# A change to a kernel

A Trainium2 kernel in raw Bass. Each change is traced through the code before it is run; then its result is given, and at the end why.

## The inputs

From the reference program:

~~~python
D_MODEL = 1024
BATCH = 1
SEQ = 1024
DEPTH = 1
DEC_BATCH = 8
DEC_SEQ = 4
PAST_LEN = 8192
PAGE_SIZE = 128
GROUP_DIM = 64
W_A = 6 * GROUP_DIM
W_B = 4 * GROUP_DIM
W_C = 6 * GROUP_DIM
D_MIX = W_A + W_B + W_C
D_IN = 2 * W_A + W_B + 3 * W_C
CONV_A_WIDTH = 31
CONV_A_HIST = CONV_A_WIDTH - 1
POOL_WINDOWS = (2, 4, 8, 16)
POOL_GROUP = W_B // len(POOL_WINDOWS)
POOL_HIST = max(POOL_WINDOWS) - 1
CONV_C_WIDTH = 3
CONV_C_HIST = CONV_C_WIDTH - 1
N_EXPERT_GROUPS = 4
EXPERTS_PER_GROUP = 4
N_EXPERTS = N_EXPERT_GROUPS * EXPERTS_PER_GROUP
TOP_K = 2
D_EXPERT = 512
LN_EPS = 1e-5
DEEPNORM_ALPHA = (2 * DEPTH) ** 0.25
DEEPNORM_BETA = (8 * DEPTH) ** -0.25
kernel_name = 'hybrid_conv_pool_shortconv_hiermoe_step'
_drawn_inputs = setup_inputs
def setup_inputs(seed: int = 0) -> dict:
    key = jax.random.key(seed)
    ks = jax.random.split(key, 32)
    f = jnp.float32
    nrm = lambda k, shape, s: jax.random.normal(k, shape, f) * s
    L = DEPTH
    return {
        'x_prompt': nrm(ks[0], (BATCH, SEQ, D_MODEL), 1.0),
        'x_sample': nrm(ks[1], (DEC_BATCH, DEC_SEQ, D_MODEL), 1.0),
        'state_conv_a': nrm(ks[2], (L, DEC_BATCH, CONV_A_HIST, W_A), 0.5),
        'state_pool_b': nrm(ks[3], (L, DEC_BATCH, POOL_HIST, W_B), 1.0),
        'state_conv_c': nrm(ks[4], (L, DEC_BATCH, CONV_C_HIST, W_C), 0.5),
        'w_in': nrm(ks[5], (L, D_MODEL, D_IN), D_MODEL ** -0.5),
        'b_in': nrm(ks[6], (L, D_IN), 0.02),
        'conv_a_w': nrm(ks[7], (L, CONV_A_WIDTH, W_A), CONV_A_WIDTH ** -0.5),
        'conv_a_b': nrm(ks[8], (L, W_A), 0.02),
        'ln_a_g': 1.0 + nrm(ks[9], (L, W_A), 0.02),
        'ln_a_b': nrm(ks[10], (L, W_A), 0.02),
        'w_pool': nrm(ks[11], (L, len(POOL_WINDOWS), POOL_GROUP, POOL_GROUP), POOL_GROUP ** -0.5),
        'pool_scale': 1.0 + nrm(ks[12], (L, W_B), 0.1),
        'conv_c_w': nrm(ks[13], (L, CONV_C_WIDTH, W_C), CONV_C_WIDTH ** -0.5),
        'w_out': nrm(ks[14], (L, D_MIX, D_MODEL), DEEPNORM_BETA * D_MIX ** -0.5),
        'b_out': nrm(ks[15], (L, D_MODEL), 0.02),
        'ln1_g': 1.0 + nrm(ks[16], (L, D_MODEL), 0.02),
        'ln1_b': nrm(ks[17], (L, D_MODEL), 0.02),
        'w_router_group': nrm(ks[18], (L, D_MODEL, N_EXPERT_GROUPS), D_MODEL ** -0.5),
        'b_router_group': nrm(ks[19], (L, N_EXPERT_GROUPS), 0.01),
        'w_router_expert': nrm(ks[20], (L, D_MODEL, N_EXPERTS), D_MODEL ** -0.5),
        'b_router_expert': nrm(ks[21], (L, N_EXPERTS), 0.01),
        'w_gate': nrm(ks[22], (L, N_EXPERTS, D_MODEL, D_EXPERT), D_MODEL ** -0.5),
        'w_up': nrm(ks[23], (L, N_EXPERTS, D_MODEL, D_EXPERT), D_MODEL ** -0.5),
        'w_down': nrm(ks[24], (L, N_EXPERTS, D_EXPERT, D_MODEL), DEEPNORM_BETA * D_EXPERT ** -0.5),
        'ln2_g': 1.0 + nrm(ks[25], (L, D_MODEL), 0.02),
        'ln2_b': nrm(ks[26], (L, D_MODEL), 0.02),
    }
def setup_inputs(seed=0):
    import zlib
    import numpy as np
    out = dict(_drawn_inputs(seed))
    spreads = {}
    factors = {'conv_a_b': 4.577,
     'ln_a_g': 20.035,
     'ln_a_b': 41.254,
     'b_out': 11.719,
     'b_router_group': 22.072,
     'b_router_expert': 20.41,
     'ln2_g': 21.992,
     'ln2_b': 21.958,
     'pool_scale': 3.786,
     'state_conv_c': 2.714}
    for name, (base, spread) in spreads.items():
        noise = np.random.default_rng([zlib.crc32(name.encode()), seed]).standard_normal(out[name].shape)
        drawn = base * np.exp(spread * noise) if base else spread * noise
        out[name] = __import__('jax').numpy.asarray(drawn.astype(out[name].dtype))
    for name, factor in factors.items():
        out[name] = (out[name] * factor).astype(out[name].dtype)
    return out
~~~

## The kernel

This version passes the check below. Parts that the changes do not touch are left out, as marked.

~~~python
from contextlib import ExitStack
import concourse.bass as bass
from concourse import mybir
F32 = mybir.dt.float32
F32R = mybir.dt.float32r
BF16 = mybir.dt.bfloat16
I32 = mybir.dt.int32
U32 = mybir.dt.uint32
ALU = mybir.AluOpType
ACT = mybir.ActivationFunctionType
AX = mybir.AxisListType.X
ds = bass.ds
P = 128
D = 1024
SEQ, DECB, DECT = 1024, 8, 4
NS = DECB * DECT
TOK = SEQ + NS
KD = D // P
NT = (TOK + P - 1) // P
# ... lines 20 to 28 left out
NG, EPG = 4, 4
NE = NG * EPG
F = 512
# ... lines 32 to 34 left out
MAXT = (2 * TOK + NE * (P - 1)) // P
# ... lines 36 to 55 left out
def build(nc, x_prompt, x_sample, st_a, st_b, st_c, w_in, b_in, conv_a_w, conv_a_b, ln_a_g, ln_a_b,
# ... lines 57 to 62 left out
    yp, ys = y_p[0], y_s.rearrange("b t d -> (b t) d")
    with ExitStack() as ctx:
# ... lines 65 to 67 left out
        def S(name):
            if name not in sems:
                sems[name] = ctx.enter_context(nc.semaphore(name))
            return sems[name]
# ... lines 72 to 79 left out
        NTI = sb("NTI", [P, 2 * NE], I32)
# ... lines 81 to 90 left out
        wrt = const(KD * (NG + NE))
        brt = const(NG + NE)
# ... lines 93 to 146 left out
        OHB = mx(2 * NT * NE).rearrange("p (k i e) -> p k i e", k=2, i=NT)
        OH1, OH2 = (OHB[:, k].rearrange("p i (g j) -> p i g j", g=NG) for k in range(2))
        prod = mx(NT * NE).rearrange("p (i g j) -> p i g j", i=NT, g=NG)
        Mb = mx(NT * NE // 2).bitcast(BF16).rearrange("p (i e) -> p i e", i=NT)
        ntf, inc, exc, ci, ci2 = (mx(NE) for _ in range(5))
# ... lines 152 to 167 left out
        scat, scat_s = (mx(1).bitcast(U32) for _ in range(2))
# ... lines 169 to 171 left out
        xg, yrow, hid = F2[:, 0:D], F2[:, TOK:TOK + D], F2[:, 2 * TOK:2 * TOK + F]
# ... lines 173 to 182 left out
        prods = [(mix[:, 5 + c], F2[:, TOK:2 * TOK], mix[:, 6 + c] if c < CC - 1 else gs) for c in range(CC)]
        PER_A, PER_B = P // LAS, P // LBS
        squares = F2[:, 3 * TOK:4 * TOK].rearrange("p (c t) -> p c t", c=CA)
        sample_prod = mix[:, 7, 0:DECT * DECB * TAPS].rearrange("p (t b j) -> p t b j", t=DECT, b=DECB)
        vec_rows = MIX[:, 0:2 * P].rearrange("p (s n) -> p s n", s=2)
        hist_a = MIX[:, 2 * P:2 * P + 2 * WA].rearrange("p (s n) -> p s n", s=2)
        hist_b = MIX[:, 2 * P + 2 * WA:2 * P + 2 * WA + WB]
        hist_c = MIX[:, 2 * P + 2 * WA + WB:2 * P + 3 * WA + WB]
        jobs = ([(f"m{g}", "centred", 3 * (g + 1)) for g in range(3)]
                + [("a0", "state_out_a", 1), ("a1", "state_out_a", 2), ("v0", "stdev_a", 1),
                   ("a2", "state_out_a", 3), ("a3", "state_out_a", 4), ("v1", "stdev_a", 2),
                   ("c0", "state_out_bc", 1), ("c1", "state_out_bc", 2), ("v2", "stdev_a", 3),
                   ("p00", "pool_out", 1), ("p10", "pool_out", 2), ("b01", "state_out_bc", 4), ("b2", "state_out_bc", 5)]
                + [(f"p{c}{g}", "pool_out", CB * g + c + 1) for g in range(1, 3) for c in range(CB)])
        job_no = {name: j for j, (name, _, _) in enumerate(jobs)}
        MB = {name: 6 + j % 2 for j, (name, _, _) in enumerate(jobs)}
        def misc_ready(eng, name):
            eng.wait_ge(S("misc_done"), job_no[name] + 1)
        def conv_steps(eng, c):
            eng.wait_ge(S("gate_mul"), 2 * (c + 1))
            w_all = pcA[:, c::CA].rearrange("p (o j) -> p o j", o=1).to_broadcast((P, DECB, TAPS))
            if c > 0:
                eng.wait_ge(S("sample_conv"), 2 * c)
            for t in range(DECT):
                eng.tensor_tensor(sample_prod[:, t], aS[:, c, :, t:t + TAPS], w_all, ALU.mult
                                  ).then_inc(S("sample_taps"), 1)
            sem, base = S("conv_taps"), 2 * TAPS * c
            accs = (bank(6), bank(7))
            outs = (mix[:, c, 0:512], mix[:, c, 512:SEQ])
            for j in range(TAPS):
                w = pcA[:, j * CA + c:j * CA + c + 1]
                ins_ = (aP[:, c, j:j + 512], aP[:, c, j + 512:j + SEQ])
                for h in range(2):
                    if j == 0:
                        if c > 0:
                            eng.wait_ge(sem, base - 1 + h)
                        ins = eng.tensor_scalar(accs[h], ins_[h], w, pcol(COL_CB + c), ALU.mult, ALU.add)
                    else:
                        eng.wait_ge(sem, base + 2 * (j - 1) + h + 1)
                        ins = eng.scalar_tensor_tensor(accs[h] if j < TAPS - 1 else outs[h], ins_[h], w, accs[h],
                                                       ALU.mult, ALU.add)
                    ins.then_inc(sem, 1)
                    if j == 1 and h == 1:
                        tail = mix[:, c, SEQ:]
                        eng.wait_ge(S("sample_taps"), DECT * (c + 1))
                        eng.tensor_reduce(tail.rearrange("p (b t) -> p t b", b=DECB), sample_prod, AX, ALU.add
                                          ).then_inc(S("sample_conv"), 1)
                    if j == 2 and h == 1:
                        eng.wait_ge(S("sample_conv"), 2 * c + 1)
# ... lines 232 to 239 stand in the diff
            return (xg if NORMS[k] == NT else x1c[NORMS[k]])[0:norm_rows(k)]
        def normed(k):
            b = 2 if k % 2 == 0 else 0
            return PS[0:norm_rows(k), b:b + 2, :].rearrange("p b n -> p (b n)")
        def x_bank(i):
            return 2 + 2 * (i % 3)
        def group_of(i):
            return (i * P + rows_of(i) - 1) // GRP
        N_U, N_C, N_BG = 2 * CA, 2 * CA + CB, 2 * CA + CB + 2 * CC
        def wait_lo(eng, e, u):
            eng.wait_ge(S("unit_lo"), 6 * e + u + 1)
        def lo_unit(eng, e, u):
            _h, l = unit_parts(u)
            eng.wait_ge(S("unit_hi"), 6 * e + u + 1)
            eng.tensor_tensor(by_row(u, l), raw_rows(u), by_row(u, unit_parts(u)[0].bitcast(F32)), ALU.subtract
                              ).then_inc(S("unit_lo"), 1)
        def unit_parts(u):
            if u < 4:
                return wo[:, 0, 2 * u:2 * u + 2, :], wo[:, 1, 2 * u:2 * u + 2, :]
            return wd[:, 0, 2 * (u - 4):2 * (u - 3), :], wd[:, 1, 2 * (u - 4):2 * (u - 3), :]
        def unit_raw(u):
            return unit[u].rearrange("p (k n) -> p k n", k=2)
        def raw_rows(u):
            if u < 4:
                return unit[u].rearrange("p (s k f) -> p k s f", s=2, k=2)
            return unit_raw(u)
        def by_row(u, part):
            return part.rearrange("p k (s f) -> p k s f", s=2) if u < 4 else part
        def first_last(eng, e):
            return [eng.value_load(NTI[0:1, ds(e + h * NE, 1)], min_val=0, max_val=MAXT - 1) for h in range(2)]
        def expert_tiles(eng, tile):
            eng.wait_ge(S("counts_ready"), 2)
            def one(e, splits):
                first, last = first_last(eng, e)
                with eng.If(first < last):
                    with eng.Fori(first, last) as t:
                        tile(t, e, False)
                tile(last, e, splits)
            with eng.Fori(0, NE - 1) as e:
                one(e, True)
            one(NE - 1, None)
        def load_unit(sp, e, u):
            if u < 4:
                for h, w in enumerate((w_gate, w_up)):
                    src = w[0, ds(e, 1)].rearrange("a (p k) f -> p (a k) f", p=P)[:, 2 * u:2 * u + 2, :]
                    sp.dma_start(unit[u][:, h * D:(h + 1) * D].rearrange("p (k f) -> p k f", k=2), src
                                 ).then_inc(S(f"unit_raw{u}"), 16)
            else:
                v = u - 4
# ... lines 289 to 301 left out
        def _(sp):
# ... lines 303 to 360 left out
            misc_ready(sp, "b2")
            load_wo(2)
            sp.wait_ge(S("tap_products"), CC)
            load_wo(3)
            sp.wait_ge(S("state_out_bc"), 5)
            for b in range(DECB):
                r = (b % PER_B) * LBS + DECT
                sp.dma_start(nb_s[0, b], out_b[r:r + HB, b // PER_B, :]).then_inc(S("state_stored_bc"), 16)
            sp.dma_start(nb_p[0, 0], out_b[0:HB, 2, :]).then_inc(S("state_stored_bc"), 16)
            sp.wait_ge(S("win_lo"), NCH)
            sp.wait_ge(S("state_stored_a"), 16 * DECB)
            sp.wait_ge(S("state_stored_bc"), 16 * (2 * DECB + 3))
            for dst, src in ((bc_bo, b_out), (bc_g1, ln1_g), (bc_b1, ln1_b)):
                sp.dma_start(dst, src[0:1, :].to_broadcast((P, D))).then_inc(S("ln1_rows"), 16)
            misc_ready(sp, "v2")
            sp.wait_ge(S("ln_a_norm"), 9)
            load_t(0)
            sp.wait_ge(S("short_conv"), 2 * CC)
            load_t(1)
            load_t(2)
            for i in range(NT):
                sp.wait_ge(S("x1_ready"), i + 1)
                M = rows_of(i)
                sp.dma_start(x1_dram[i * P:i * P + M, :], trow[(i + 2) % 3][0:M]).then_inc(S("x1_stored"), 16)
                sp.dma_start(acc_dram[i * P:i * P + M, :], trow[(i + 2) % 3][0:M]).then_inc(S("sum_stored"), 16)
                if i == 0:
                    sp.dma_start(x1_dram[TOK:TOK + P, :], trow[2]).then_inc(S("pad_stored"), 16)
                    sp.dma_start(acc_dram[TOK:TOK + P, :], trow[2]).then_inc(S("pad_stored"), 16)
                    sp.wait_ge(S("pad_stored"), 32)
                if i + 3 < NT:
                    sp.wait_ge(S("x1_stored"), 16 * (i + 1))
                    sp.wait_ge(S("sum_stored"), 16 * (i + 1))
                    sp.wait_ge(S("x1_turned"), i + 1)
                    load_t(i + 3)
                if i == 0:
                    for u in range(4):
                        sp.wait_ge(S("wo_lo"), u + 1)
                        load_unit(sp, 0, u)
            sp.wait_ge(S("mix_lo"), NT)
            for u in (4, 5):
                load_unit(sp, 0, u)
            def load_expert(e):
                for u in range(6):
                    wait_lo(sp, e - 1, u)
                    load_unit(sp, e, u)
            load_expert(1)
            with sp.Fori(2, NE) as e:
                load_expert(e)
            for u in range(6):
                wait_lo(sp, NE - 1, u)
# ... lines 411 to 426 stand in the diff
            def then(ins):
                pool.wait_ge(own.sem, own(ins))
            own(pool.memset(ident, 0.0))
            own(pool.memset(ones, 1.0))
            own(pool.memset(TRI[:, :, :], 1.0))
            own(pool.memset(wpool, 0.0))
            own(pool.memset(epsc, EPS))
            for a, hist in ((aP, HA), (bP, HB), (cP, HC)):
                own(pool.memset(a[:, :, 0:hist], 0.0))
            own(pool.iota(tpos, [[1, HB + 1]], base=1, channel_multiplier=0, allow_small_or_imprecise_dtypes=True))
            pool.wait_ge(own.sem, own.n)
            pool.affine_select(out=ident, in_=ident, compare_op=ALU.not_equal, fill=1.0, base=0,
                               pattern=[[-1, P]], channel_multiplier=1).then_inc(S("ident_ready"), 1)
            pool.affine_select(out=TRI[:, 0, :], in_=TRI[:, 0, :], compare_op=ALU.is_gt, fill=0.0, base=0,
                               pattern=[[1, P]], channel_multiplier=-1).then_inc(S("ident_ready"), 1)
            def win_lo(n, q):
                pool.wait_ge(S("win_hi"), n + 1)
                pool.tensor_tensor(win[:, q, 1], wraw[q].rearrange("p (k m) -> p k m", k=KD),
                                   win[:, q, 0].bitcast(F32), ALU.subtract).then_inc(S("win_lo"), 1)
            def gate_mul(m, n, P_, S_, c, hist):
                pool.wait_ge(S("projected"), n)
                pool.wait_ge(S("history_in"), 4)
                p_, s_ = P_[:, ds(c, 1), hist:hist + SEQ], S_[:, ds(c, 1), :, hist:hist + DECT]
                pool.tensor_tensor(p_, p_, gs[:, 0:SEQ].rearrange("p (a t) -> p a t", a=1), ALU.mult
                                   ).then_inc(S("gate_mul"), 1)
                pool.tensor_tensor(s_, s_, gs[:, SEQ:].rearrange("p (a b t) -> p a b t", a=1, b=DECB), ALU.mult
                                   ).then_inc(S("gate_mul"), 1)
            win_lo(0, 0)
            win_lo(1, 1)
            for g in range(4):
                h = 64 * (g % 2)
                pool.dma_start(wpool[h:h + 64, (g // 2) * P + h:(g // 2) * P + h + 64], w_pool[0, g]
                               ).then_inc(S("wpool_in"), 16)
            pool.dma_start(wrt.rearrange("p (k c) -> p k c", k=KD)[:, :, 0:NG],
                           w_rg[0].rearrange("(k p) c -> p k c", p=P)).then_inc(S("router_in"), 16)
            pool.dma_start(wrt.rearrange("p (k c) -> p k c", k=KD)[:, :, NG:NG + NE],
                           w_re[0].rearrange("(k p) c -> p k c", p=P)).then_inc(S("router_in"), 16)
            pool.dma_start(brt[:, 0:NG], b_rg[0:1, :].to_broadcast((P, NG))).then_inc(S("router_in"), 16)
            pool.dma_start(brt[:, NG:], b_re[0:1, :].to_broadcast((P, NE))).then_inc(S("router_in"), 16)
            with pool.Fori(0, CA) as c:
                win_lo(2 * c + 2, 0)
                gate_mul(c, 2 * c + 2, aP, aS, c, HA)
                win_lo(2 * c + 3, 1)
            sums = Tally(S("window_sums"))
            t, u = wsum_p, wsum_s
            def window_sum(c, i):
                lo, step = 2 ** (i + 1) - 1, 2 ** i
                a = bP[:, c] if i == 0 else t[(i - 1) % 2]
                b = bS[:, c] if i == 0 else u[(i - 1) % 2]
                if i > 0:
                    pool.wait_ge(sums.sem, sums.n)
                sums(pool.tensor_tensor(t[i % 2][:, lo:LB], a[:, lo:LB], a[:, lo - step:LB - step], ALU.add))
                sums(pool.tensor_tensor(u[i % 2][:, :, lo:LBS], b[:, :, lo:LBS], b[:, :, lo - step:LBS - step],
                                        ALU.add))
# ... lines 481 to 494 left out
            def short_conv(c):
                o, p1, p2 = prods[c]
                pool.wait_ge(S("tap_products"), c + 1)
                pool.tensor_tensor(o, o, p1, ALU.add).then_inc(S("short_conv"), 1)
                pool.wait_ge(S("short_conv"), 2 * c + 1)
                pool.tensor_tensor(o, o, p2, ALU.add).then_inc(S("short_conv"), 1)
# ... lines 501 to 532 left out
                               allow_small_or_imprecise_dtypes=True))
            pool.memset(epso, EPS / ALPHA ** 2).then_inc(S("tail_eps"), 1)
            pool.memset(carrier[:, 1:2], 0.0).then_inc(S("y_copied"), 1)
            pool.wait_ge(S("y_copied"), 1)
            pool.wait_ge(S("pad_stored"), 32)
            pool.wait_ge(S("sum_stored"), 16 * NT)
            pool.dma_start(first_dram, carrier[:, 1:2]).then_inc(S("y_stored"), 16)
            def index(t):
                pool.tensor_copy(idxc, table[:, ds(t, 1)]).then_inc(S("index_copied"), 1)
            def gather(t):
                pool.wait_ge(S("index_copied"), t + 1)
                pool.tensor_tensor(carrier[:, 0:1], epsc, epsc, ALU.add)
                pool.indirect_dma_start(xg, None, x1_dram, bass.IndirectOffsetOnAxis(ap=idxc, axis=0),
                                        bounds_check=TOK - 1, oob_is_err=False
                                        ).then_inc(S("rows_in"), 16)
            pool.wait_ge(S("table_ready"), 1)
            index(0)
            pool.wait_ge(S("x1_stored"), 16 * NT)
            gather(0)
            pool.wait_ge(S("rows_in"), 16)
            index(1)
            pool.wait_ge(S("xe_turned"), 1)
            gather(1)
            pool.wait_ge(S("rows_in"), 32)
            index(2)
            def finish_last(t):
                pool.wait_ge(S("y_stored"), 16 * t + 16)
                pool.tensor_copy(scat, table[:, ds(t, 1)]).then_inc(S("scatter_index"), 1)
                pool.wait_ge(S("scatter_index"), t + 1)
                pool.tensor_tensor(carrier[:, 2:3], epsc, epsc, ALU.add).then_inc(S("sums_ready"), 1)
                pool.wait_ge(S("rows_in"), 16 * t + 32)
                pool.tensor_tensor(carrier[:, 3:4], epsc, epsc, ALU.add)
                pool.indirect_dma_start(xg, None, acc_dram, bass.IndirectOffsetOnAxis(ap=scat, axis=0),
                                        bounds_check=TOK - 1, oob_is_err=False
                                        ).then_inc(S("last_rows"), 16)
                pool.tensor_copy(scat_s, table_s[:, ds(t, 1)]).then_inc(S("sample_index"), 1)
            def tile(t, e, last):
                if last is None:
                    finish_last(t)
                    return
                pool.wait_ge(S("xe_turned"), t + 2)
                gather(t + 2)
                pool.wait_ge(S("y_stored"), 16 * t + 16)
                pool.tensor_copy(scat, table[:, ds(t, 1)]).then_inc(S("scatter_index"), 1)
                pool.wait_ge(S("scatter_index"), t + 1)
                pool.wait_ge(S("y_copied"), t + 2)
                pool.tensor_tensor(carrier[:, 3:4], epsc, epsc, ALU.add)
                pool.indirect_dma_start(acc_dram, bass.IndirectOffsetOnAxis(ap=scat, axis=0), yrow, None,
                                        compute_op=ALU.add).then_inc(S("y_stored"), 16)
# ... lines 582 to 601 stand in the diff
                act.wait_ge(S(f"win_raw{q}"), 16 * ((n - q) // 2 + 1) if isinstance(n, int) else (n - q) * 8 + 16)
                act.activation(win[:, q, 0], wraw[q].rearrange("p (k m) -> p k m", k=KD), ACT.Copy
                               ).then_inc(S("win_hi"), 1)
            win_hi(0, 0)
            def x_hi(i, M):
                act.wait_ge(S("x_turned"), i + 1)
                for h in range(2):
                    act.activation(xT[:, 0, 4 * h:4 * h + 4, ds(i * P, M)],
                                   bank(x_bank(i) + h).rearrange("p (k m) -> p k m", k=4)[:, :, 0:M], ACT.Copy
                                   ).then_inc(S("x_hi"), 1)
            for i in range(NT):
                x_hi(i, rows_of(i))
            win_hi(1, 1)
            def evacuate(n, q, col_, func, dst_p, dst_s):
                act.wait_ge(S("multiplied"), n + 1)
                b = pcol(col_)
                for g in range(2):
                    act.activation(dst_p(g * GRP, GRP), bank(3 * q + g, GRP), func, bias=b)
                act.activation(dst_p(2 * GRP, LASTP), bank(3 * q + 2, LASTP), func, bias=b)
                act.activation(dst_s, bank(3 * q + 2, GRP)[:, LASTP:].rearrange("p (b t) -> p b t", b=DECB),
                               func, bias=b).then_inc(S("projected"), 1)
            def to_ext(n, q, col_, P_, S_, c, hist, func=ACT.Identity):
                evacuate(n, q, col_, func,
                         lambda a, m: P_[:, ds(c, 1), hist + a:hist + a + m].rearrange("p a t -> p (a t)"),
                         S_[:, ds(c, 1), :, hist:hist + DECT].rearrange("p a b t -> p (a b) t"))
            def to_gs(n, q, col_, func):
                evacuate(n, q, col_, func, lambda a, m: gs[:, a:a + m],
                         gs[:, SEQ:].rearrange("p (b t) -> p b t", b=DECB))
            act.wait_ge(S("vectors_ready"), 2)
            def gated(c):
                to_ext(2 * c, 0, BLK_VAL + c, aP, aS, c, HA)
                win_hi(2 * c + 2, 0)
                if not (isinstance(c, int) and c == 0):
                    act.wait_ge(S("gate_mul"), 2 * c)
                to_gs(2 * c + 1, 1, BLK_GATE + c, ACT.Sigmoid)
                win_hi(2 * c + 3, 1)
            gated(0)
            with act.Fori(1, CA) as c:
                gated(c)
            for q in range(CB):
                to_ext(N_U + q, q, BLK_U + q, bP, bS, q, HB)
                win_hi(N_U + q + 2, q)
            def window_scale(c):
                act.wait_ge(S("window_sums"), 4 if c == 0 else 12)
                m = mix[:, CA + c]
                for h in range(2):
                    r = slice(64 * h, 64 * h + 64)
                    w = winv[r, c:c + 1]
                    act.activation(m[r, HB + 1:SEQ], wsum_p[h][r, 2 * HB + 1:LB], ACT.Copy, scale=w)
# ... lines 651 to 760 left out
                               ACT.Copy).then_inc(S("x1T_ready"), 1)
            def hi_unit(e, u):
                h, _l = unit_parts(u)
                act.wait_ge(S(f"unit_raw{u}"), (32 if u < 4 else 16) * (e + 1))
                act.activation(by_row(u, h), raw_rows(u), ACT.Copy).then_inc(S("unit_hi"), 1)
            for i in range(NT):
                M = rows_of(i)
                if i + 2 < NT:
                    act.wait_ge(S("out_multiplied"), i + 1)
                    mix_hi(i + 2)
                if i == NT - 1:
                    act.wait_ge(S("out_multiplied"), NT)
                    hi_unit(0, 0)
                act.wait_ge(S("stats1"), i + 1)
                act.activation(sd[i % 2][0:M], mv[i % 2][0:M, 1:2], ACT.Sqrt, bias=epsc[0:M]).then_inc(S("stdev1"), 1)
                if i == NT - 1:
                    turn_copy(i - 1)
                act.wait_ge(S("norm1"), 2 * (i + 1))
                r = trow[(i + 2) % 3][0:M]
                act.activation(r, r, ACT.Identity, bias=nmr[i % 2][0:M], scale=rstd[i % 2][0:M]
                               ).then_inc(S("x1_normed"), 1)
                if 0 < i < NT - 1:
                    turn_copy(i - 1)
            for u in (1, 2):
                hi_unit(0, u)
            turn_copy(NT - 1)
            hi_unit(0, 3)
            act.wait_ge(S("logits_less"), 1)
            act.activation(g36[4], g36[3], ACT.Exp).then_inc(S("exps"), 1)
            act.wait_ge(S("logits_less"), 2)
            act.activation(g9[5], g9[4], ACT.Exp).then_inc(S("exps"), 1)
            for u in (4, 5):
                hi_unit(0, u)
            def xe_hi(t):
                act.wait_ge(S("xe_turned"), t + 1)
                act.activation(xe[:, 0], PS[:, 2:4, :].rearrange("p b (k m) -> p (b k) m", k=4), ACT.Copy
                               ).then_inc(S("xe_hi"), 1)
            for h, sem in enumerate(("half_turned", "xe_turned")):
                act.wait_ge(S(sem), 1)
                act.activation(xe[:, 0, 4 * h:4 * h + 4], bank(2 + h).rearrange("p (k m) -> p k m", k=4), ACT.Copy
                               ).then_inc(S("half_hi" if h == 0 else "xe_hi"), 1)
            def y_copy(t):
                act.wait_ge(S("unit_used"), 6 * t + 6)
                act.wait_ge(S("y_stored"), 16 * t + 16)
                act.wait_ge(S("gates_ready"), 1)
                act.activation(yrow, PS[:, 5:7, :].rearrange("p b n -> p (b n)"), ACT.Copy,
                               scale=gates[:, ds(t, 1)]).then_inc(S("y_copied"), 1)
            def norms_last(t):
                act.wait_ge(S("hidden"), 2 * t + 2)
# ... lines 810 to 816 stand in the diff
                    act.wait_ge(S("norm2"), 2 * (k + 1))
                    if k >= 2:
                        act.wait_ge(S("out_scaled"), k - 1)
                    act.activation(normed(k), r, ACT.Identity, bias=nmr[q][0:M], scale=rstd[q][0:M]
                                   ).then_inc(S("out_normed"), 1)
            def tile(t, e, last):
                act.wait_ge(S("first_half"), t + 1)
                act.activation(hid[:, 0:256], bank(0)[:, 0:256], ACT.Silu).then_inc(S("silu_done"), 1)
                if last:
                    for u in (0, 1):
                        act.wait_ge(S("unit_used"), 6 * t + u + 1)
                        hi_unit(e + 1, u)
                act.wait_ge(S("hid_turned"), 2 * t + 1)
                act.activation(he[:, 0, 0:2, :], bank(4)[:, 0:256].rearrange("p (k m) -> p k m", k=2), ACT.Copy
                               ).then_inc(S("he_hi"), 1)
                act.wait_ge(S("unit_used"), 6 * t + 4)
                act.activation(hid[:, 256:512], bank(1)[:, 0:256], ACT.Silu).then_inc(S("silu_done"), 1)
                if last is not None:
                    xe_hi(t + 1)
                act.wait_ge(S("hid_turned"), 2 * t + 2)
                act.activation(he[:, 0, 2:4, :], bank(4)[:, 256:512].rearrange("p (k m) -> p k m", k=2), ACT.Copy
                               ).then_inc(S("he_hi"), 1)
                if last:
                    for u in (2, 3):
                        hi_unit(e + 1, u)
                if last is None:
                    norms_last(t)
                    return
                y_copy(t)
                if last:
                    for u in (4, 5):
                        hi_unit(e + 1, u)
            act.wait_ge(S("tail_eps"), 1)
            expert_tiles(act, tile)
        @block.vector
        def _(dve):
            own = Tally(S("dve_setup"))
            for c in range(CB):
                for h in range(2):
                    w = 2.0 ** (2 * c + h + 1)
                    own(dve.memset(winv[64 * h:64 * h + 64, c:c + 1], 1.0 / w))
                    own(dve.memset(wmin[64 * h:64 * h + 64, c:c + 1], w))
            dve.wait_ge(own.sem, own.n)
            dve.wait_ge(S("ident_ready"), 2)
            for c in range(CB):
                own(dve.tensor_scalar(rc[:, c], tpos, wmin[:, c:c + 1], None, ALU.min))
            dve.wait_ge(own.sem, own.n)
            dve.reciprocal(rcnt, rcnt).then_inc(S("rcnt_ready"), 1)
            def x_lo(i, M):
# ... lines 866 to 887 left out
            for g in range(3):
                misc_ready(dve, f"m{g}")
                for c in range(CA):
                    m = mix[:, c, g * GRP:(g + 1) * GRP]
                    dve.scalar_tensor_tensor(m, bank(MB[f"m{g}"], GRP), -1.0 / WA, m, ALU.mult, ALU.add
# ... lines 893 to 900 left out
            def short_mul(c, groups=range(3)):
                dve.wait_ge(S("short_conv"), 2 * (c + 1))
                for g in groups:
# ... lines 904 to 908 left out
                    dve.scalar_tensor_tensor(m, bank(3 * (c % 2) + g, GRP), pcol(BLK_BG + c), m, ALU.add, ALU.mult
# ... lines 910 to 938 left out
            def logits(i):
                M = rows_of(i)
                dve.wait_ge(S("routed"), i + 1)
                dve.tensor_tensor(L[0:M, i, :], bank(6, NG + NE, M), brt[0:M], ALU.add).then_inc(S("logits"), 1)
            for i in range(NT):
# ... lines 944 to 946 left out
                dve.scalar_tensor_tensor(r, r, ALPHA, bc_bo[0:M], ALU.mult, ALU.add).then_inc(S("residual"), 1)
                dve.wait_ge(S("residual"), i + 1)
                dve.wait_ge(S("out_multiplied"), i + 1)
                for h in range(2):
                    dve.tensor_tensor(r[:, h * 512:(h + 1) * 512], bank(out_bank(i, h), rows=M),
                                      r[:, h * 512:(h + 1) * 512], ALU.add).then_inc(S("out_taken"), 1)
# ... lines 953 to 962 left out
                dve.tensor_tensor(r, r, bc_b1[0:M], ALU.add).then_inc(S("x1_ready"), 1)
# ... lines 964 to 989 left out
            do(dve.tensor_reduce(esel, prod.rearrange("p i g j -> p i j g"), AX, ALU.add))
            first_max(esel, v1, eq, oh1, m9)
            do(dve.scalar_tensor_tensor(esel2, oh1, -3.0e38, esel, ALU.mult, ALU.add))
# ... lines 993 to 998 left out
            do(dve.tensor_tensor(Mb, flat[0], flat[1], ALU.add))
            for lo in range(NS, P, 32):
                dve.memset(Mb[lo:lo + 32, NT - 1, :], 0.0).then_inc(S("choices"), 1)
            dve.wait_ge(S("ranked"), 1)
            counts_ps = bank(7)[:, NT * NE:(NT + 1) * NE]
            ciI, ci2I = ci.bitcast(I32), ci2.bitcast(I32)
            do(dve.tensor_scalar(ciI, counts_ps, float(P - 1), None, ALU.add))
            do(dve.tensor_scalar(ci2I, ciI, 7, None, ALU.logical_shift_right))
            do(dve.tensor_scalar(ntf, ci2I, 1.0, None, ALU.max))
            do(dve.tensor_tensor_scan(inc, ones[:, 0:NE], ntf, 0.0, ALU.mult, ALU.add))
            do(dve.tensor_tensor(exc, inc, ntf, ALU.subtract))
            dve.tensor_copy(NTI[:, 0:NE], exc).then_inc(S("counts_ready"), 1)
            dve.tensor_scalar(NTI[:, NE:2 * NE], inc, -1.0, None, ALU.add).then_inc(S("counts_ready"), 1)
            ri, rhi, rlo, rlf, tcol, slf = r18
            rk = bank(7, NT * NE).rearrange("p (i e) -> p i e", i=NT)
            key = prod.rearrange("p i g j -> p i (g j)")
            do(dve.scalar_tensor_tensor(key, exc.rearrange("p (o e) -> p o e", o=1).to_broadcast((P, NT, NE)), float(P),
                                        rk, ALU.mult, ALU.add))
            do(dve.tensor_tensor(OHB, OHB, key.rearrange("p (k i) e -> p k i e", k=1).to_broadcast((P, 2, NT, NE)),
                                 ALU.mult))
            do(dve.tensor_reduce(slf, OHB, AX, ALU.add))
# ... lines 1020 to 1025 left out
            do(dve.tensor_scalar(slf, rlf, -1.0, tokid[:, NT:], ALU.mult, ALU.add))
# ... lines 1027 to 1037 left out
                                  ALU.is_equal).then_inc(S("one_hot"), 1)
            dve.wait_ge(S("exps"), 2)
            do(dve.tensor_reduce(gsum, ge, AX, ALU.add))
            do(dve.reciprocal(gp, gsum))
            do(dve.tensor_scalar(rs, ex, ALPHA, ALPHA, ALU.mult, ALU.add))
            do(dve.reciprocal(rs, rs))
            do(dve.tensor_tensor(wgt[:, 0], rs, gp, ALU.mult))
            do(dve.tensor_tensor(wgt[:, 1], wgt[:, 0], ex, ALU.mult))
            dve.wait_ge(S("table_sum"), 1)
            do(dve.tensor_copy(tabf, bank(6, 2 * NTAB)))
            dve.scalar_tensor_tensor(table, tabf[:, 0:NTAB], padc, tabf[:, NTAB:], ALU.add, ALU.add
                                     ).then_inc(S("table_ready"), 1)
            part = [wpart[0][:, 0], wpart[0][:, 1], wpart[1][:, 0]]
            do(dve.tensor_copy(part[0], wgt))
            do(dve.tensor_tensor(wrem[0], wgt, part[0], ALU.subtract))
            do(dve.tensor_copy(part[1], wrem[0]))
            do(dve.tensor_tensor(part[2], wrem[0], part[1], ALU.subtract))
            for h in range(3):
                dve.tensor_tensor(otw[:, :, :, h, :], ohe,
                                  part[h].rearrange("p k (i m) -> p k i m", m=1).to_broadcast(four), ALU.mult
                                  ).then_inc(S("gate_hot"), 1)
            lo_unit(dve, 0, 1)
            lo_unit(dve, 0, 2)
            def xe_lo(t):
                dve.wait_ge(S("xe_hi"), t + 1)
                dve.tensor_tensor(xe[:, 1], PS[:, 2:4, :].rearrange("p b (k m) -> p (b k) m", k=4),
                                  xe[:, 0].bitcast(F32), ALU.subtract).then_inc(S("xe_lo"), 1)
            for h, sem in enumerate(("half_hi", "xe_hi")):
                dve.wait_ge(S(sem), 1)
                ins = dve.tensor_tensor(xe[:, 1, 4 * h:4 * h + 4], bank(2 + h).rearrange("p (k m) -> p k m", k=4),
                                        xe[:, 0, 4 * h:4 * h + 4].bitcast(F32), ALU.subtract)
            ins.then_inc(S("xe_lo"), 1)
            dve.wait_ge(S("gate_sum"), 1)
            do(dve.tensor_copy(gatep, bank(7, 3 * NTAB)))
            do(dve.tensor_tensor(gates, gatep[:, 2 * NTAB:], gatep[:, NTAB:2 * NTAB], ALU.add))
            dve.tensor_tensor(gates, gates, gatep[:, 0:NTAB], ALU.add).then_inc(S("gates_ready"), 1)
            do(dve.tensor_scalar(tabf[:, 0:NTAB], tabf[:, 0:NTAB], padc, None, ALU.add))
            do(dve.tensor_tensor(tabf[:, 0:NTAB], tabf[:, 0:NTAB], tabf[:, NTAB:], ALU.add))
            do(dve.tensor_scalar(tabf[:, NTAB:], tabf[:, 0:NTAB], float(SEQ), 4096.0, ALU.is_lt, ALU.mult))
            dve.scalar_tensor_tensor(table_s, tabf[:, 0:NTAB], -float(SEQ), tabf[:, NTAB:], ALU.add, ALU.add
                                     ).then_inc(S("sample_table"), 1)
            for u in (3, 4, 5):
                lo_unit(dve, 0, u)
            def finish(k):
                dve.wait_ge(S("out_normed"), k + 1)
                dve.tensor_tensor(norm_row(k), normed(k), bc_g2[0:norm_rows(k)], ALU.mult
                                  ).then_inc(S("out_scaled"), 1)
            def norms_last(t):
                dve.wait_ge(S("ln2_rows"), 32)
# ... lines 1087 to 1095 stand in the diff
                    stats(k, r, "2")
                    if k > 0:
                        finish(k - 1)
                    dve.wait_ge(S("stdev2"), k + 1)
                    dve.reciprocal(rstd[q][0:M], sd[q][0:M]).then_inc(S("norm2"), 1)
                    dve.wait_ge(S("norm2"), 2 * k + 1)
                    dve.tensor_scalar(nmr[q][0:M], mv[q][0:M, 0:1], rstd[q][0:M], -1.0, ALU.mult, ALU.mult
                                      ).then_inc(S("norm2"), 1)
                finish(NT)
                for k in (NT - 1, NT):
                    M, r = norm_rows(k), norm_row(k)
                    dve.wait_ge(S("out_scaled"), k + 1)
                    dve.wait_ge(S("out_ready"), k)
                    dve.tensor_tensor(r, r, bc_b2[0:M], ALU.add).then_inc(S("out_ready"), 1)
            def tile(t, e, last):
                def hidden(h):
                    dve.wait_ge(S("silu_done"), 2 * t + h + 1)
                    v = hid[:, h * 256:(h + 1) * 256]
                    dve.tensor_tensor(v, v, bank(h)[:, 256:512], ALU.mult).then_inc(S("hidden"), 1)
                def he_lo(h):
                    dve.wait_ge(S("he_hi"), 2 * t + h + 1)
                    dve.tensor_tensor(he[:, 1, 2 * h:2 * h + 2, :],
                                      bank(4)[:, h * 256:(h + 1) * 256].rearrange("p (k m) -> p k m", k=2),
                                      he[:, 0, 2 * h:2 * h + 2, :].bitcast(F32), ALU.subtract).then_inc(S("he_lo"), 1)
                hidden(0)
                if last:
                    lo_unit(dve, e + 1, 0)
                he_lo(0)
                hidden(1)
                if last:
                    lo_unit(dve, e + 1, 1)
                he_lo(1)
                if last is None:
                    norms_last(t)
                    return
                xe_lo(t + 1)
                if last:
                    for u in (2, 3, 4, 5):
                        lo_unit(dve, e + 1, u)
            expert_tiles(dve, tile)
        @block.tensor
        def _(pe):
            def turn(out, in_, n):
                return pe.transpose(out, in_, ident[0:n, 0:n])
            pe.wait_ge(S("ident_ready"), 2)
            def turn_x(i):
                M = rows_of(i)
                pe.wait_ge(S(f"x_rows{i}"), 16)
                if i >= 3:
                    pe.wait_ge(S("x_lo"), 2 * (i - 2))
# ... lines 1146 to 1281 left out
            def route(i):
# ... lines 1283 to 1287 left out
                for c in range(KD):
                    mm = pe.matmul(bank(6, NG + NE, M), x1T[:, c, 0:M], wrt[:, c * 20:(c + 1) * 20],
# ... lines 1290 to 1327 left out
            rk = bank(7, NT * NE)
            mflat = Mb.rearrange("p i e -> p (i e)")
            pe.matmul(rk, TRI[:, 0, :], mflat, start=True, stop=False, skip_group_check=True)
            for i in range(NT - 1):
                n = NT - 1 - i
                pe.matmul(rk.rearrange("p (i e) -> p i e", i=NT)[:, i + 1:, :], TRI[:, 1, :],
                          Mb[:, i:i + 1, :].to_broadcast((P, n, NE)), start=False, stop=(i == NT - 2),
                          skip_group_check=True)
            for i in range(NT):
                mm = pe.matmul(bank(7)[:, NT * NE:(NT + 1) * NE], TRI[:, 1, :], Mb[:, i, :],
# ... lines 1338 to 1346 left out
            def turn_xe(t):
                pe.wait_ge(S("rows_in"), 16 * t + 16)
                for c in range(KD):
                    mm = turn(bank(2 + c // 4)[:, (c % 4) * P:(c % 4 + 1) * P], xg[:, c:D:KD], P)
# ... lines 1351 to 1364 left out
            for c in range(KD):
                mm = turn(bank(2 + c // 4)[:, (c % 4) * P:(c % 4 + 1) * P], xg[:, c:D:KD], P)
# ... lines 1367 to 1369 left out
            def tile(t, e, last):
# ... lines 1371 to 1386 left out
                if last is not None:
                    turn_xe(t + 1)
                pe.wait_ge(S("he_lo"), 2 * t + 1)
                pe.wait_ge(S("y_copied"), t + 1)
# ... lines 1391 to 1427 left out
~~~

## The check

Each version is built for the chip and then run in the instruction-level simulator with its race detector on. The run must end, and the outputs must be finite and agree with the reference within bounds. A version can fail by a data race, a semaphore race, a deadlock, NaN or inf, wrong values, a read of memory that it has not written, or a refusal by the build. The simulator fills memory that was never written with NaN and refuses most reads of bytes that still belong to an earlier tile. The race detector takes semaphore waits and drains, with what follows from them, as order. Queue order serves between TensorE's matmuls and transposes, except in the row-tile case below; on another engine it does not order a compute instruction's write after an earlier compute instruction's read, whatever the distance. It also counts as data races, when nothing orders them, two engines on one PSUM bank and 32-partition quadrant, reads included; two matmuls from different row tiles of one tiling mode into one bank and quadrant; and two Pool instructions in which different Q7 cores both read or both write the same 16 partitions, the cores being counted from each operand's start partition. A wait on an engine's compute instruction covers its earlier compute instructions. Most reads of SBUF or PSUM bytes last written under another tensor's name are refused, padding included.

## Change 1, to the kernel above

~~~diff
--- before.py
+++ after.py
@@ -232,8 +232,8 @@
                         eng.tensor_scalar(tail, tail, pcol(COL_CB + c), None, ALU.add).then_inc(S("sample_conv"), 1)
         def out_bank(i, h):
             return ((3, 7), (0, 1))[i % 2][h]
-        LAST_AT = 5
-        NORMS = list(range(LAST_AT)) + [NT] + list(range(LAST_AT, NT))
+        NORMS = [NT - 1, 0, 1, NT] + list(range(2, NT - 1))
+        LAST_AT, LATE = NORMS.index(NT), 6
         def norm_rows(k):
             return P if NORMS[k] == NT else rows_of(NORMS[k])
         def norm_row(k):
@@ -411,16 +411,19 @@
             sp.dma_start(bc_g2, ln2_g[0:1, :].to_broadcast((P, D))).then_inc(S("ln2_rows"), 16)
             sp.dma_start(bc_b2, ln2_b[0:1, :].to_broadcast((P, D))).then_inc(S("ln2_rows"), 16)
             sp.wait_ge(S("sums_ready"), 1)
-            for i in range(NT):
+            for i in NORMS:
+                if i == NT:
+                    continue
                 M = rows_of(i)
                 sp.dma_start(x1c[i][0:M], acc_dram[i * P:i * P + M, :]).then_inc(S(f"x1_back{i}"), 16)
             for k, i in enumerate(NORMS):
                 if i < NT:
                     sp.wait_ge(S("out_ready"), k + 1)
                     sp.dma_start(ys if i == NT - 1 else yp[i * P:(i + 1) * P, :], x1c[i][0:rows_of(i)]
-                                 ).then_inc(S("stored"), 16)
+                                 ).then_inc(S("sample_stored" if i == NT - 1 else "stored"), 16)
             sp.wait_ge(S("last_stored"), 32)
-            sp.wait_ge(S("stored"), 16 * NT)
+            sp.wait_ge(S("sample_stored"), 16)
+            sp.wait_ge(S("stored"), 16 * (NT - 1))
         @block.gpsimd
         def _(pool):
             own = Tally(S("pool_setup"))
@@ -582,20 +585,27 @@
                 pool.wait_ge(S("rows_in"), 16 * t + 48)
                 index(t + 3)
             pool.wait_ge(S("counts_ready"), 2)
+            _first, last = first_last(pool, NE - 1)
             pool.wait_ge(S("sample_table"), 1)
             expert_tiles(pool, tile)
             pool.wait_ge(S("ln2_rows"), 32)
+            pool.wait_ge(S("last_rows"), 16)
             for k in range(NT + 1 - 2):
                 M, r = norm_rows(k), norm_row(k)
+                if k == LATE:
+                    pool.wait_ge(S("out_ready"), LAST_AT + 1)
+                    pool.wait_ge(S("sample_index"), 1)
+                    pool.wait_ge(S("sample_stored"), 16)
+                    pool.indirect_dma_start(ys, bass.IndirectOffsetOnAxis(ap=scat_s, axis=0), xg, None,
+                                            bounds_check=NS - 1, oob_is_err=False).then_inc(S("last_stored"), 16)
+                if k == LAST_AT - 2:
+                    pool.wait_ge(S("y_copied"), last + 2)
+                    pool.tensor_tensor(xg, xg, yrow, ALU.add).then_inc(S("last_added"), 1)
                 pool.wait_ge(S("out_scaled"), k + 1)
                 pool.tensor_tensor(r, r, bc_b2[0:M], ALU.add).then_inc(S("out_ready"), 1)
-            pool.wait_ge(S("out_ready"), LAST_AT + 1)
-            pool.wait_ge(S("sample_index"), 1)
-            pool.wait_ge(S("stored"), 16 * NT)
+            pool.wait_ge(S("stored"), 16 * (NT - 1))
             pool.indirect_dma_start(yp, bass.IndirectOffsetOnAxis(ap=scat, axis=0), xg, None,
                                     bounds_check=SEQ - 1, oob_is_err=False).then_inc(S("last_stored"), 16)
-            pool.indirect_dma_start(ys, bass.IndirectOffsetOnAxis(ap=scat_s, axis=0), xg, None,
-                                    bounds_check=NS - 1, oob_is_err=False).then_inc(S("last_stored"), 16)
         @block.scalar
         def _(act):
             def win_hi(n, q):
@@ -810,7 +820,7 @@
                 act.activation(warm, epso, ACT.Sqrt).then_inc(S("tail_warm"), 1)
                 for k in range(NT + 1):
                     q, M, r = k % 2, norm_rows(k), norm_row(k)
-                    if k == LAST_AT:
+                    if k == LAST_AT - 1:
                         y_copy(t)
                     act.wait_ge(S("stats2"), k + 1)
                     act.activation(sd[q][0:M], mv[q][0:M, 1:2], ACT.Sqrt, bias=epso[0:M]).then_inc(S("stdev2"), 1)
@@ -1087,9 +1097,6 @@
                 for k, i in enumerate(NORMS):
                     q, M, r = k % 2, norm_rows(k), norm_row(k)
                     if i == NT:
-                        dve.wait_ge(S("last_rows"), 16)
-                        dve.wait_ge(S("y_copied"), t + 2)
-                        dve.tensor_tensor(r, r, yrow, ALU.add).then_inc(S("last_added"), 1)
                         dve.wait_ge(S("last_added"), 1)
                     else:
                         dve.wait_ge(S(f"x1_back{i}"), 16)
~~~

### Trace

1. Hunks in order.
   - `NORMS`/`LAST_AT`: the norm order changes, and `LATE = 6` is new.
   - SP: the `x1_back{i}` loads follow `NORMS`. The sample store gets its own semaphore `sample_stored`, and the `stored` totals become 16*(NT-1).
   - Pool: a `value_load` pair goes before `expert_tiles`. The `last_rows` wait, the `xg += yrow` add and the `ys` scatter go into the norm loop, and the `yp` scatter stays at the end.
   - ACT: `y_copy(t)` moves to k = LAST_AT-1.
   - DVE: two waits and the add are removed, and the `last_added` wait stays.

2. Constants. TOK = 1056, so NT = 9. NORMS = [8, 0, 1, 9, 2, 3, 4, 5, 6, 7], ten entries, each of 0..9 once. LAST_AT = 3, so ACT copies at k=2 and Pool adds at k=1. Pool's loop is `range(NT + 1 - 2)`, k = 0..7. LATE = 6 falls inside it, so the `ys` scatter is emitted once. DVE finishes k = 8 and 9.

3. SP loads. Does loading tile 8 first touch bytes still in use? All nine loads were already issued back to back after `sp.wait_ge(S("sums_ready"), 1)` with no wait between them, so the order among them carried no protection. `sums_ready` is raised in `finish_last` after `y_stored >= 16*t+16`, so every scatter-add into `acc_dram` has landed. Each DVE norm waits for its own `x1_back{i}`, which matches the index i. The placement of `x1c` is left out; its set of loads is unchanged.

4. SP stores. k=0 waits `out_ready >= 1` and stores 32 rows to `ys` on `sample_stored`. k=1 and 2 wait 2 and 3. k=3 is skipped. k=4..9 wait 5..10. `stored` gets eight increments of 16, 128 in all, equal to 16*(NT-1) in both waiters. `sample_stored` reaches exactly 16 from one DMA. Both are full counts, so neither wait can be met by a partial set of completions.

5. `out_ready` producers. Pool raises it to 1..8. DVE waits `out_ready >= 8` before raising to 9, then 9 before 10. Two engines increment it, but the order is fixed. SP's wait for 1 refers to Pool's k=0, whose row is `x1c[8][0:32]`. That is the row stored.

6. Register on Pool. `_first, last = first_last(pool, NE - 1)` stands after `counts_ready >= 2`, so both `NTI` halves are written and not rewritten in the printed lines. It reads column 31 for `last`, the same columns as the final `one(NE - 1, None)`. `tile(t, e, last)` has its own parameter, so the outer name is not shadowed wrongly. The value stays live across the loops. It comes from `value_load`, not from a raw register, and nothing shown rewrites it.

7. The count `last + 2`. `y_copied` gets 1 from Pool's `carrier` memset, then one per ACT `y_copy` for tiles 0..last: last+2 in total. With last = 20 that is 22, and only the final copy brings the count there. The removed DVE wait had the value `t + 2` with t = last, the same number.

8. Possible deadlock over the moved copy.
   - ACT k=0: needs `stats2` 1 and `norm2` 2, both from DVE k=0 with `x1_back8`.
   - DVE k=1: stats, then `finish(0)` after `out_normed` 1; it gets `stdev2` 2 from ACT k=1.
   - ACT k=2: starts with `y_copy`, which waits `unit_used >= 6t+6`, `y_stored >= 16t+16` and `gates_ready`. The PE work needs `he_lo` 2t+2 at most from DVE, issued before `norms_last`, so no norm is needed. The lines for PE's `unit_used` increments are left out.
   - Pool k=0 waits `out_scaled` 1, given by `finish(0)`. Pool k=1 waits `y_copied`, given by ACT k=2, adds, and raises `last_added`.
   - DVE k=2: `finish(1)` needs `out_normed` 2; then it waits `stdev2` 3, which follows ACT's copy. DVE k=3 waits `last_added` and proceeds.
   - Pool k=1 then waits `out_scaled` 2, from DVE k=2. No cycle appears.

9. Data into the add. `xg` is filled by the `acc_dram` gather on `last_rows`. Pool waits 16 before its loop, the full count. `yrow` is written by ACT only after tile t-1's scatter-add completed. The add is two fp32 SBUF inputs, all 128 partitions from partition 0, on Pool: legal, and every core keeps to its own 16 partitions. PSUM is not touched by it.

10. Did the removed DVE waits protect something else? DVE's next uses are `stats` on `xg` after `last_added`, and `finish(3)` writing `xg` after `out_normed` 4. Both follow from Pool's add, which itself follows `last_rows` and `y_copied`. Pool k=3 waits `out_scaled` 4 before `xg += bc_b2`, so its write follows both the earlier add and DVE's write.

11. PSUM. `normed(k)` uses banks 2-3 for even k and 0-1 for odd; `y_copy` reads banks 5-6. ACT k=2 overwrites banks 2-3 after `out_scaled >= 1`, meaning `finish(0)` has read them. k=3 waits 2, k=9 waits 8. No printed engine other than ACT touches 5-6 after `unit_used 6t+6`.

12. Shapes with tile 8 first. k=0 uses 32 rows in `sd[0]`, `mv[0]`, `nmr[0]` and `normed(0)`; k=2 uses 128. Does k=2 read rows k=0 left unwritten? It rewrites `sd[q][0:M]`, `rstd` and `nmr` with M=128 before reading. `nmr[0]` is rewritten at k=2 after `stdev2` 3, whose ACT instruction follows the k=0 `out_normed`. The body of `stats` is left out.

13. The `ys` scatter at k=6. `out_ready >= 4` covers Pool's k=3 write of `xg`, since the first eight increments are all Pool's. `sample_index >= 1` covers `scat_s`. `sample_stored >= 16` puts it after SP's plain store of `ys`, so the scatter wins over the stale row. SP's store needs only `out_ready` 1, so this wait ends. Afterwards `xg` is only read.

14. The `yp` scatter waits `stored >= 128`, so it follows all eight plain `yp` stores. It inherits `out_ready >= 4` from k=6. `scat` was waited through `scatter_index` and is not rewritten. SP needs `out_ready` 10 for its last store, coming from DVE, which needs only Pool k=7. The two scatters give `last_stored` 32, as SP expects.

15. Weighing. The riskiest new access is Pool's `xg += yrow`; `pool.wait_ge(S("last_rows"), 16)` and `pool.wait_ge(S("y_copied"), last + 2)` close it, with `last_added` handing it to DVE. The early `ys` scatter is closed by `sample_stored`. What remains is the long-lived register and left-out lines that might use `LAST_AT`. No fault follows from the printed lines, so the forecast is that the version passes.

Verdict before the run: it passes the check (chance of passing: 88 in 100).

### Result

The version passed the check. It also gave the right result on a Trainium2 chip.

## Why change 1 passed

A near version deadlocked:

~~~text
DeadlockException: Deadlock detected!
simulate(): machine quiescent with 5 timeline(s) still parked — deadlock:
  The program has branches, so an instruction said to be still to come may never run.
  Core 0: SP is stuck at I-4672 (UnconditionalBranch, just after kernel.py:422): stored (Sem159) is 128 and must be >= 144. Everything found on this core that adds to it has run; SP I-368 (DMACopy, kernel.py:422) is the last in program order.
[cut]
~~~

From that version to this one:

~~~diff
--- before.py
+++ after.py
@@ -423,5 +423,6 @@
                                  ).then_inc(S("sample_stored" if i == NT - 1 else "stored"), 16)
             sp.wait_ge(S("last_stored"), 32)
-            sp.wait_ge(S("stored"), 16 * NT)
+            sp.wait_ge(S("sample_stored"), 16)
+            sp.wait_ge(S("stored"), 16 * (NT - 1))
         @block.gpsimd
         def _(pool):
@@ -820,5 +821,5 @@
                 for k in range(NT + 1):
                     q, M, r = k % 2, norm_rows(k), norm_row(k)
-                    if k == LAST_AT:
+                    if k == LAST_AT - 1:
                         y_copy(t)
                     act.wait_ge(S("stats2"), k + 1)
~~~

SP's final waits were the easiest place to break. Of the ten positions in `NORMS`, nine store: `x1c[8]` to `ys` on `sample_stored`, and eight full tiles to `yp` on `stored`. So `stored` ends at 8 * 16 = 128. The passing version ends with `sp.wait_ge(S("sample_stored"), 16)` and `sp.wait_ge(S("stored"), 16 * (NT - 1))`, that is 16 and 128.

The near version kept `sp.wait_ge(S("stored"), 16 * NT)`, which asks for 144. Its message says that `stored` is 128, must be >= 144, and that everything found that adds to it has run. The rule comes from the code's count, and the message confirms it: a wait may not exceed the sum of the increments.

The other differing line, `if k == LAST_AT:` against `if k == LAST_AT - 1:`, is not blamed. With the copy at k=3, ACT reaches it after k=2, which needs `out_scaled` 1 and the `stats2` and `norm2` counts that DVE gives at k=2, before its wait on `last_added`; Pool k=0 also needs `out_scaled` 1, and Pool's add at k=1 can go on once the copy is made. The message shows all of the `stored` DMAs already run.

Elsewhere Pool's add is ordered by `last_rows` and `pool.wait_ge(S("y_copied"), last + 2)`, and handed to DVE by `last_added`. The `ys` scatter is ordered after SP's plain store by `pool.wait_ge(S("sample_stored"), 16)`.

The trace in hindsight. The forecast was right. Step 4 decided it: eight increments of 16 on `stored`, 128 in all, "equal to 16*(NT-1) in both waiters", which is the count that the near version missed. Steps 8 to 10 and 13 give sound orders for the moved copy, the add and the scatter. Step 14 is false in "which needs only Pool k=7": before raising `out_ready` to 10, DVE also waits `out_scaled` 10, whose `finish(NT)` needs ACT's `out_normed` 10. The conclusion stands. Step 1 is false in placing the `last_rows` wait in Pool's norm loop: the diff puts it before the loop, as step 9 says, and nothing rests on the slip. Steps 3, 8 and 12 left placement of `x1c`, PE's `unit_used` increments and the body of `stats` open. The pass settles these, and the long-lived register of step 6, for the simulator; the separate chip run gave the right result.

To carry over. When some DMAs of a loop move to a new semaphore, recount the increments left on the old one and compare them with every wait on it, including the final waits of the issuing engine.
